# A change to a kernel

A Trainium2 kernel in Tile for eight cores. Each change is traced through the code before it is run; then its result is given, and at the end why.

## The inputs

From the reference program:

~~~python
D_MODEL = 1024
BATCH = 1
SEQ = 2048
DEPTH = 1
HG_HEADS = 8
HG_DK = 128
HG_DV = D_MODEL // HG_HEADS
HG_CHUNK = 64
RET_HEADS = 8
RET_DV = D_MODEL // RET_HEADS
RET_DK = RET_DV // 2
RET_CHUNK = 128
ROPE_BASE = 10000.0
EPS = 1e-6
HG_Q = HG_HEADS * HG_DK
HG_V = HG_HEADS * HG_DV
RET_Q = RET_HEADS * RET_DK
RET_V = RET_HEADS * RET_DV
SPLITS = [HG_Q, HG_Q, HG_V, HG_V, RET_Q, RET_Q, RET_V, RET_V, D_MODEL, D_MODEL]
D_IN = sum(SPLITS)
kernel_name = "hybrid_hgrn2_retention_gated_block"
_drawn_inputs = setup_float32
def setup_float32(seed: int = 0) -> dict:
    key = jax.random.key(0)
    ks = jax.random.split(key, 12)
    f32 = jnp.float32
    x = jax.random.normal(ks[0], (BATCH, SEQ, D_MODEL), f32)
    c = jax.random.normal(ks[1], (BATCH, D_MODEL), f32)
    norm_g = 1.0 + 0.05 * jax.random.normal(ks[2], (DEPTH, D_MODEL), f32)
    w_ada = 0.5 * D_MODEL ** -0.5 * jax.random.normal(ks[3], (DEPTH, D_MODEL, 3 * D_MODEL), f32)
    b_ada = 0.02 * jax.random.normal(ks[4], (DEPTH, 3 * D_MODEL), f32)
    w_in = D_MODEL ** -0.5 * jax.random.normal(ks[5], (DEPTH, D_MODEL, D_IN), f32)
    hg_lb_logits = 0.5 * jax.random.normal(ks[6], (DEPTH + 1, HG_Q), f32)
    hg_norm_g = 1.0 + 0.05 * jax.random.normal(ks[7], (DEPTH, HG_V), f32)
    ret_norm_g = 1.0 + 0.05 * jax.random.normal(ks[8], (DEPTH, RET_V), f32)
    w_out = D_MODEL ** -0.5 * jax.random.normal(ks[9], (DEPTH, D_MODEL, D_MODEL), f32)
    final_g = 1.0 + 0.05 * jax.random.normal(ks[10], (D_MODEL,), f32)
    return {"x": x, "c": c, "norm_g": norm_g, "w_ada": w_ada, "b_ada": b_ada,
            "w_in": w_in, "hg_lb_logits": hg_lb_logits, "hg_norm_g": hg_norm_g,
            "ret_norm_g": ret_norm_g, "w_out": w_out, "final_g": final_g}
def setup_float32(seed=0):
    import zlib
    import numpy as np
    out = dict(_drawn_inputs(seed))
    spreads = {}
    factors = {'norm_g': 4.096, 'b_ada': 3.833, 'hg_lb_logits': 8.0, 'hg_norm_g': 8.0, 'ret_norm_g': 8.0}
    for name, (base, spread) in spreads.items():
        noise = np.random.default_rng([zlib.crc32(name.encode()), seed]).standard_normal(out[name].shape)
        drawn = base * np.exp(spread * noise) if base else spread * noise
        out[name] = __import__('jax').numpy.asarray(drawn.astype(out[name].dtype))
    for name, factor in factors.items():
        out[name] = (out[name] * factor).astype(out[name].dtype)
    return out
def setup_inputs():
    return {k: jnp.asarray(v).astype(jnp.bfloat16) for k, v in setup_float32(0).items()}
~~~

## The kernel

This version passes the check below.

~~~python
import numpy as np
import ml_dtypes
import concourse.bass as bass
from concourse import mybir
BF = mybir.dt.bfloat16
F32 = mybir.dt.float32
U16 = mybir.dt.uint16
A = mybir.AluOpType
AF = mybir.ActivationFunctionType
D, L, P = 1024, 2048, 128
NB, CB = 4, 4
EPS = 1e-6
GROUP = [list(range(8))]
LEVELS = (1, 2, 4, 8, 16, 32, 64)
def input_shard_spec():
    return {"c": (None, ("core_a", "core_b", "hbm")), "w_ada": (None, ("core_a", "core_b", "hbm"), None)}
def _tables():
    pos = np.arange(L, dtype=np.float64)
    inv = 1.0 / (10000.0 ** np.linspace(0.0, 1.0, 32))
    ang = pos[:, None] * inv[None, :]
    cs = np.stack([np.cos(ang), np.sin(ang)])
    cs = cs.reshape(2, 16, P, 32).transpose(2, 0, 1, 3)
    rot = np.zeros((8, P, 2, 16, 2, 32))
    gam = np.zeros((8, P, 1), np.float32)
    i = np.arange(P, dtype=np.float64)
    for h in range(8):
        g = 1.0 - 2.0 ** (-5.0 - h)
        rot[h, :, :, :, 0, :] = cs * (g ** (i + 1))[:, None, None, None]
        rot[h, :, :, :, 1, :] = cs * (g ** -(i + 1) * 64.0 ** -0.5)[:, None, None, None]
        gam[h] = g ** 128
    s = np.arange(P)[:, None]
    masks = np.zeros((P, 7 * 64 + P + P), np.uint16)
    for li, c in enumerate(LEVELS):
        t = np.array([u for u in range(P) if (u // c) % 2 == 1])[None, :]
        masks[:, li * 64:(li + 1) * 64] = (s // (2 * c) == t // (2 * c)) & ((s // c) % 2 == 0)
    masks[:, 448:448 + P] = np.eye(P)
    masks[:, 448 + P:] = s <= np.arange(P)[None, :]
    return (rot.reshape(8, P, 2048).astype(ml_dtypes.bfloat16), gam, masks,
            np.eye(P).astype(ml_dtypes.bfloat16))
def kernel(tc, ins, outs):
    nc = tc.nc
    ET = mybir.EngineType
    with tc.manual_schedule(engines={ET.PE, ET.DVE, ET.Activation, ET.Pool, ET.SP}):
        _kernel(tc, nc, ins, outs[0])
def _kernel(tc, nc, ins, out):
    V, S, G, T = nc.vector, nc.scalar, nc.gpsimd, nc.tensor
    rot_np, gam_np, mask_np, eye_np = _tables()
    rot_d = nc.inline_tensor(rot_np, name="rot_tab")
    gam_d = nc.inline_tensor(gam_np, name="gam_tab")
    mask_d = nc.inline_tensor(mask_np, name="mask_tab")
    eye_d = nc.inline_tensor(eye_np, name="eye_tab")
    with tc.sbuf_pool(name="const", bufs=1) as cp, \
            tc.sbuf_pool(name="work", bufs=2) as wp, \
            tc.psum_pool(name="psum", bufs=2) as pp:
        def ptile(tag, shape=(P, 512), dt=F32, bufs=2):
            return pp.tile(list(shape), dt, tag=tag, name=tag, bufs=bufs)
        def const(name, shape, dt=BF):
            return cp.tile(list(shape), dt, name=name)
        eye = const("eye", [P, P])
        rows = const("rows", [42, P])
        xt = [const(f"xt{j}", [P, D]) for j in range(2)]
        wada = const("wada", [P, 3 * D])
        W = const("W", [P, 8, 1152])
        wout = const("wout", [P, 8, D])
        rot = const("rot", [P, 2, 16, 64])
        gam = const("gam", [P, 1], F32)
        masks = const("masks", [P, 704], U16)
        gnrm = const("gnrm", [P, 2, P])
        fing = const("fing", [P, D])
        mhalf = const("mhalf", [P, 16], F32)
        ones = const("ones", [P, P])
        warm = const("warm", [P, 512])
        mall = const("mall", [P, 8, 16], F32)
        gall = const("gall", [P, 8, 8], F32)
        hTp = [const(f"hTp{j}", [P, 2, 8, 8, 64]) for j in range(2)]
        hT = [hTp[b // 2][:, b % 2] for b in range(NB)]
        mrecv = [const(f"mrecv{j}", [P, 8, P]) for j in range(2)]
        orecv = [const(f"orecv{j}", [P, 8, D]) for j in range(2)]
        csl32 = const("csl32", [P, 3], F32)
        csl = const("csl", [P, 1])
        ccol = const("ccol", [P, 1])
        S.dma_start(out=ccol[:], in_=ins["c"].rearrange("o p -> p o"))
        V.memset(mhalf[:], -0.5)
        S.activation(csl32[:, 2:3], mhalf[:, 0:1], AF.Sigmoid)
        S.dma_start(out=wada[:, 0:2048], in_=ins["w_ada"][0, :, 0:2048])
        pid = nc.sync.partition_id()
        SP = nc.sync
        def load_x(j, h):
            SP.dma_start(out=xt[j][64 * h:64 * h + 64, :],
                         in_=ins["x"][0, bass.ds(pid * 64 + 512 * (2 * j + h), 64), :])
        wi = ins["w_in"][0].rearrange("(k p) n -> p k n", p=P)
        def loadw(dst, src, n):
            SP.dma_start(out=W[:, :, dst:dst + n], in_=wi[:, :, bass.ds(pid * n + src, n)])
        def hold(ap):
            V.memset(ap, 0.0)
        load_x(0, 0)
        load_x(0, 1)
        SP.dma_start(out=eye[:], in_=eye_d[:, :])
        loadw(128, 1024, 128)
        SP.dma_start(out=rows[0:24, :], in_=ins["b_ada"].rearrange("o (k p) -> (o k) p", p=P))
        SP.dma_start(out=rows[24:32, :], in_=ins["norm_g"].rearrange("o (k p) -> (o k) p", p=P))
        SP.dma_start(out=rows[32:34, :], in_=ins["hg_lb_logits"][:, bass.ds(pid * 128, 128)])
        SP.dma_start(out=rows[34:42, :], in_=ins["final_g"].rearrange("(k p) -> k p", p=P))
        loadw(0, 0, 128)
        loadw(256, 2048, 128)
        SP.dma_start(out=wada[:, 2048:3072], in_=ins["w_ada"][0, :, 2048:3072])
        V.memset(warm[:], 0.0)
        V.memset(ones[:], 1.0)
        def dummy(n):
            pw = ptile("st", bufs=1)
            for _ in range(n):
                T.matmul(pw[:], ones[:], warm[:], start=True, stop=True)
        dummy(8)
        S.activation(csl32[:, 0:1], ccol[:], AF.Sigmoid)
        V.tensor_tensor(csl[:], ccol[:], csl32[:, 0:1], A.mult)
        mpart = const("mpart", [P, 24], F32)
        amod = const("amod", [P, 24], F32)
        gate = const("gate", [P, D])
        snd = [const(f"snd{b}", [P, 8, 64]) for b in range(NB)]
        xsq = const("xsq", [P, D])
        xn = [const(f"xn{j}", [P, D]) for j in range(2)]
        xr = const("xr", [P, 8], F32)
        pt = ptile("tr", (P, 1024), BF, 1)
        cc_box = tc.collective(replica_groups=GROUP, sems=15, stream="all",
                               shared_outs=[mall[:], gall[:]] + hT + [t[:] for t in mrecv] + [t[:] for t in orecv])
        cc = cc_box.__enter__()
        def bcast(i, dst, src, pat, kw="repeat"):
            inc = cc.remote_dma_broadcast_einops(dst, src, remote_sem=cc.sems[i], **{kw: pat})
            cc.wait_inc(cc.sems[i], inc, acquire=[dst])
        RP, HP, AP_ = "R p f -> S p R f", "R p k f -> S p k R f", "R p S f -> S p R f"
        pm = ptile("proj")
        for n in range(16):
            T.matmul(pm[:, n:n + 1], wada[:, 128 * n:128 * n + 128], csl[:], start=True, stop=True)
        V.tensor_copy(mpart[:, 0:16], pm[:, 0:16])
        dummy(9)
        bcast(0, mall[:], mpart[:, 0:16], RP)
        def xnorm(j):
            S.activation(xsq[:, 0:640], xt[j][:, 0:640], AF.Square, accum_out=xr[:, 4 * j:4 * j + 1])
            V.tensor_tensor(xsq[:, 640:1024], xt[j][:, 640:1024], xt[j][:, 640:1024], A.mult)
            V.tensor_reduce(xr[:, 4 * j + 1:4 * j + 2], xsq[:, 640:1024], mybir.AxisListType.X, A.add)
        def xscale(j):
            G.tensor_tensor(xr[:, 4 * j + 2:4 * j + 3], xr[:, 4 * j:4 * j + 1], xr[:, 4 * j + 1:4 * j + 2], A.add)
            G.tensor_scalar(xr[:, 4 * j + 2:4 * j + 3], xr[:, 4 * j + 2:4 * j + 3], 1.0 / D, EPS, A.mult, A.add)
            G.tensor_tensor(xr[:, 4 * j + 3:4 * j + 4], xr[:, 4 * j + 2:4 * j + 3], mhalf[:, 0:1], A.pow)
        def xmul(j):
            for h in range(2):
                V.tensor_scalar(xn[j][:, 512 * h:512 * h + 512], xt[j][:, 512 * h:512 * h + 512], xr[:, 4 * j + 3:4 * j + 4], None, A.mult)
        def xtrans(j):
            res = []
            for g in range(2):
                px = ptile("lev", (P, 512), BF)
                for k in range(4):
                    T.transpose(px[:, 128 * k:128 * k + 128], xn[j][:, 512 * g + 128 * k:512 * g + 128 * k + 128], eye[:])
                res.append(px[:].rearrange("p (k h i) -> p k h i", k=4, h=2))
            return res
        cols = const("cols", [P, 42], F32)
        lb = const("lb", [P, 4], F32)
        xnorm(0)
        xscale(0)
        T.transpose(pt[:, 0:42], rows[:], eye[0:42, 0:42])
        V.tensor_copy(cols[:], pt[:, 0:42])
        xmul(0)
        px0 = xtrans(0)
        V.tensor_copy(snd[0][:, 0:4], px0[0][:, :, 0, :])
        bcast(1, hT[0][:, 0:4], snd[0][:, 0:4], HP)
        S.copy(snd[0][:, 4:8], px0[1][:, :, 0, :])
        bcast(2, hT[0][:, 4:8], snd[0][:, 4:8], HP)
        V.tensor_reduce(amod[:, 0:16], mall[:].rearrange("p r f -> p f r"), mybir.AxisListType.X, A.add)
        V.tensor_tensor(amod[:, 0:16], amod[:, 0:16], cols[:, 0:16], A.add)
        V.scalar_tensor_tensor(amod[:, 8:16], amod[:, 8:16], 1.0, cols[:, 24:32], A.add, A.mult)
        for g in range(2):
            S.copy(snd[1][:, 4 * g:4 * g + 4], px0[g][:, :, 1, :])
        hold(W[0:1, 0, 384:385])
        loadw(384, 4096, 64)
        loadw(448, 4608, 64)
        loadw(512, 5120, 128)
        load_x(1, 0)
        load_x(1, 1)
        SP.dma_start(out=masks[:], in_=mask_d[:, :])
        V.tensor_tensor(lb[:, 0:1], cols[:, 32:33], cols[:, 33:34], A.subtract)
        S.activation(lb[:, 1:2], lb[:, 0:1], AF.Sigmoid)
        S.activation(lb[:, 2:3], lb[:, 0:1], AF.Sigmoid, scale=-1.0)
        G.tensor_scalar(lb[:, 3:4], lb[:, 2:3], -1.0, None, A.mult)
        pmg = ptile("o")
        for n in range(8):
            T.matmul(pmg[:, n:n + 1], wada[:, 2048 + 128 * n:2176 + 128 * n], csl[:], start=True, stop=True)
        dummy(8)
        def half(c):
            return slice(64 * (c % 2), 64 * (c % 2) + 64)
        Rbs = [const(f"Rbs{i}", [P, CB, P]) for i in range(2)]
        kTp = const("kTp", [P, CB, P])
        G.memset(kTp[:], 0.0)
        for i in range(2):
            G.memset(Rbs[i][:], 0.0)
        Asb = [const(f"Asb{i}", [P, CB, P]) for i in range(2)]
        qkr = [const(f"qkr{i}", [P, 2, 2, 2, 64]) for i in range(2)]
        for i in range(2):
            G.memset(Asb[i][:], 0.0)
        ofin = [const(f"ofin{j}", [P, D]) for j in range(2)]
        pending = []
        def defer(n, fn):
            pending.append([n, fn])
        def tick():
            for it in pending:
                it[0] -= 1
            ready = [it for it in pending if it[0] <= 0]
            pending[:] = [it for it in pending if it[0] > 0]
            for _, fn in ready:
                fn()
        def flush():
            while pending:
                tick()
        st = [dict() for _ in range(NB)]
        def projT(b, col):
            ps = ptile("proj")
            o4 = ps[:].rearrange("p (r i c) -> p c r i", r=2, c=CB)
            for k in range(8):
                T.matmul(o4, W[:, k, col:col + 128],
                         hT[b][:, k].rearrange("p (c r) i -> p c r i", r=2), start=(k == 0), stop=(k == 7))
                if k == 3:
                    tick()
                    yield None
            tick()
            yield ps
        def projN(b, c, lo, hi):
            ps = ptile("proj")
            for k in range(8):
                T.matmul(ps[:, 0:hi - lo], hT[b][:, k].rearrange("p r i -> p (r i)")[:, 128 * c:128 * c + 128],
                         W[:, k, lo:hi], start=(k == 0), stop=(k == 7))
                if k == 3:
                    tick()
                    yield None
            tick()
            yield ps
        def gen_qf(b):
            d = st[b]
            for ps in projT(b, 128):
                if ps is None:
                    yield
            sg = wp.tile([P, 512], F32, name="sg", bufs=1)
            S.activation(sg[:], ps[:], AF.Sigmoid)
            d["f"] = f = wp.tile([P, P, CB], F32, name="f")
            d["kk"] = kk = wp.tile([P, P, CB], BF, name="kk")
            d["Tf"] = Tf = [f[:]]
            d["Tb"] = Tb = []
            G.tensor_scalar(f[:].rearrange("p t c -> p (t c)"), sg[:], lb[:, 2:3], lb[:, 1:2], A.mult, A.add)
            n = P
            for _ in range(7):
                n //= 2
                tf = wp.tile([P, n, CB], F32, name=f"tf{n}", bufs=(2 if n == 1 else 1))
                pr = Tf[-1].rearrange("p (n two) c -> p n two c", two=2)
                G.tensor_tensor(tf[:], pr[:, :, 0, :], pr[:, :, 1, :], A.mult)
                Tf.append(tf[:])
            defer(1, lambda: V.tensor_scalar(kk[:].rearrange("p t c -> p (t c)"), sg[:], lb[:, 3:4], lb[:, 2:3], A.mult, A.add))
            def tbcopy(i):
                def go():
                    tb = wp.tile([P, P >> i, CB], BF, name=f"tb{P >> i}")
                    S.copy(tb[:], Tf[i])
                    Tb.append(tb[:])
                return go
            for i in range(7):
                defer(2 + i, tbcopy(i))
            yield
            for ps in projT(b, 0):
                if ps is None:
                    yield
            sq = wp.tile([P, 512], BF, name="sq", bufs=1)
            S.activation(sq[:], ps[:], AF.Sigmoid)
            d["q"] = q = wp.tile([P, P, CB], BF, name="q")
            defer(1, lambda: V.tensor_tensor(q[:].rearrange("p t c -> p (t c)"), ps[:], sq[:], A.mult))
            yield
        def gen_v(b):
            d = st[b]
            d["vv"] = vv = wp.tile([P, CB, 384], BF, name="vv")
            m1 = wp.tile([P, CB, 2, 2, 32], BF, name="m1", bufs=1)
            m2 = wp.tile([P, CB, 2, 2, 32], BF, name="m2", bufs=1)
            qkr_ = qkr[b % 2]
            qk = vv[:, :, 128:256].rearrange("p c (a h d) -> p c a h d", a=2, h=2)
            def rotary(c0):
                cc = slice(c0, c0 + 2)
                for hh in range(2):
                    cs = [rot[:, w, CB * b + c0:CB * b + c0 + 2, :].rearrange("p c (a d) -> p c a d", a=2) for w in range(2)]
                    G.tensor_tensor(m1[:, cc, :, hh, :], qk[:, cc, :, hh, :], cs[0], A.mult)
                    G.tensor_tensor(m2[:, cc, :, hh, :], qk[:, cc, :, hh, :], cs[1], A.mult)
                rv_ = qkr_[:, c0 // 2].rearrange("p a c (h d) -> p c a h d", h=2)
                G.tensor_tensor(rv_[:, :, :, 0, :], m1[:, cc, :, 0, :], m2[:, cc, :, 1, :], A.subtract)
                G.tensor_tensor(rv_[:, :, :, 1, :], m1[:, cc, :, 1, :], m2[:, cc, :, 0, :], A.add)
            for c in range(CB):
                for ps in projN(b, c, 256, 640):
                    if ps is None:
                        yield
                S.copy(vv[:, c, :], ps[:, 0:384])
                if c % 2:
                    rotary(c - 1)
                yield
        def gen_g(b):
            d = st[b]
            sz = wp.tile([P, CB, 512], BF, name="sz", bufs=1)
            zz = wp.tile([P, CB, 256], BF, name="zz", bufs=1)
            d["gg"] = gg = wp.tile([P, CB, 256], BF, name="gg")
            def mult_z(c, ps):
                return lambda: V.tensor_tensor(zz[:, c, :], ps[:, 0:256], sz[:, c, 0:256], A.mult)
            def mult_g(c):
                cc = slice(c - 1, c + 1)
                return lambda: V.tensor_tensor(gg[:, cc], zz[:, cc], sz[:, cc, 256:512], A.mult)
            for c in range(CB):
                if b == NB - 1 and c == 3:
                    flush()
                    gated(b, 0)
                    defer(2, lambda: trans_m(b, (0,)))
                for ps in projN(b, c, 640, 1152):
                    if ps is None:
                        yield
                S.activation(sz[:, c, :], ps[:], AF.Sigmoid)
                defer(1, mult_z(c, ps))
                if c % 2:
                    cc = slice(c - 1, c + 1)
                    G.tensor_tensor(sz[:, cc, 256:512], sz[:, cc, 256:512],
                                    gnrm[:].rearrange("p a e -> p (a e)").unsqueeze(1).to_broadcast([P, 2, 256]), A.mult)
                    defer(3, mult_g(c))
                yield
        def gen_att(b):
            d = st[b]
            q, kk, Tf, Tb = d["q"], d["kk"], d["Tf"], d["Tb"]
            qf = q[:].rearrange("p t c -> p (t c)")
            Ab = Asb[b % 2]
            qkr_ = qkr[b % 2]
            qT = wp.tile([P, 2, P], BF, name="qT", bufs=1)
            sc = wp.tile([P, CB, P], BF, name="sc", bufs=1)
            kt = wp.tile([P, CB, P], BF, name="kt", bufs=1)
            def ret_t():
                pq = ptile("tr", (P, 1024), BF, 1)
                for g in range(4):
                    T.transpose(pq[:, 128 * g:128 * g + 128], qkr_[:, g // 2, g % 2].rearrange("p c d -> p (c d)"), eye[:])
                pv = pq[:, 0:512].rearrange("p (n a t) -> p a n t", n=2, a=2)
                S.copy(qT[:], pv[:, 0])
                for c in range(2):
                    S.copy(kTp[half(c)].rearrange("p (n two) t -> p two n t", two=2)[:, c], pv[half(c), 1])
            def ret_s():
                pscr = ptile("lev")
                for c in range(CB):
                    T.matmul(pscr[:, 128 * c:128 * c + 128], kTp[:, c, :], qT[:, c // 2, :], start=True, stop=True)
                V.tensor_tensor(sc[:], pscr[:].rearrange("p (c t) -> p c t", c=CB),
                                masks[:, 576:704].unsqueeze(1).to_broadcast([P, CB, P]), A.mult)
            def ret_u():
                pst = ptile("st", bufs=1)
                for c in range(CB):
                    T.matmul(pst[half(c), 128 * c:128 * c + 128], qkr_[:, c // 2, 1, c % 2, :], d["vv"][:, c, 256:384], start=True, stop=True)
                d["R"] = Rn = wp.tile([P, CB, P], F32, name="Rn")
                d["Rb"] = Rb = Rbs[b % 2]
                for c in range(CB):
                    prev = Rn[half(c), c - 1] if c else (st[b - 1]["R"][half(c), CB - 1] if b else None)
                    new = pst[half(c), 128 * c:128 * c + 128]
                    if prev is None:
                        V.tensor_copy(Rn[half(c + 1), 0], new)
                    else:
                        V.scalar_tensor_tensor(Rn[half(c + 1), c], prev, gam[half(c)], new, A.mult, A.add)
                for c in range(2):
                    S.activation(Rb[half(c + 1)].rearrange("p (n two) t -> p two n t", two=2)[:, c],
                                 Rn[half(c + 1)].rearrange("p (n two) t -> p two n t", two=2)[:, c], AF.Copy, scale=gam[half(c + 1)])
            def intra(lhs, vo):
                po = ptile("o")
                for c in range(CB):
                    T.matmul(po[:, 128 * c:128 * c + 128], lhs(c), d["vv"][:, c, vo:vo + 128], start=(c == 0), stop=False,
                             skip_group_check=True)
                return po
            def inter(po, lhs, key):
                for c in range(CB):
                    if b or c:
                        T.matmul(po[:, 128 * c:128 * c + 128], lhs(c), d[key][:, c - 1] if c else st[b - 1][key][:, CB - 1],
                                 start=False, stop=(c == CB - 1), skip_group_check=True)
            def norms(a, po, step=CB):
                for c0 in range(0, CB, step):
                    cs = slice(c0, c0 + step)
                    for c in range(c0, c0 + step):
                        S.activation(junk[:], po[:, 128 * c:128 * c + 128], AF.Square, accum_out=ss[:, a, c:c + 1])
                    G.tensor_scalar(ss[:, a, cs], ss[:, a, cs], 1.0 / P, EPS, A.mult, A.add)
                    G.tensor_tensor(rs[:, a, cs], ss[:, a, cs], mhalf[:, 0:step], A.pow)
            ss = wp.tile([P, 2, CB], F32, name="ss")
            d["rs"] = rs = wp.tile([P, 2, CB], F32, name="rs")
            junk = wp.tile([P, P], BF, name="junk")
            d["m_"] = wp.tile([P, 2, CB, P], BF, name="m_")
            pd = ptile("lev")
            for c in range(CB):
                T.matmul(pd[:, 128 * c:128 * c + 128], kk[:, :, c], q[:, :, c], start=True, stop=True)
            V.tensor_tensor(qf, qf, Tb[0].rearrange("p t c -> p (t c)"), A.mult)
            V.copy_predicated(Ab[:], masks[:, 448:576].unsqueeze(1).to_broadcast([P, CB, P]),
                              pd[:].rearrange("p (c t) -> p c t", c=CB))
            yield 1
            for li, c2 in enumerate(LEVELS):
                qv = q[:].rearrange("p (n two w) c -> p n two w c", two=2, w=c2)
                kv = kk[:].rearrange("p (n two w) c -> p n two w c", two=2, w=c2)
                nb = 64 // c2
                pl_ = ptile("lev")
                for c in range(CB):
                    T.matmul(pl_[:, 64 * c:64 * c + 64].rearrange("p (n w) -> p n w", w=c2),
                             kk[:, :, c], qv[:, :, 1, :, c], start=True, stop=True)
                tbv = Tb[li].rearrange("p (n two) c -> p n two c", two=2)
                for dst, src in ((qv[:, :, 1], tbv[:, :, 0, :]), (kv[:, :, 0], tbv[:, :, 1, :])):
                    V.tensor_tensor(dst, dst, src.unsqueeze(2).to_broadcast([P, nb, c2, CB]), A.mult)
                Av = Ab[:].rearrange("p c (n two w) -> p c n two w", two=2, w=c2)
                if c2 == 64 or c2 == 1:
                    ov = Av[:, :, 0, 1, :] if c2 == 64 else Av[:, :, :, 1, 0]
                    V.copy_predicated(ov, masks[:, 64 * li:64 * li + 64].unsqueeze(1).to_broadcast([P, CB, 64]),
                                      pl_[:, 0:256].rearrange("p (c t) -> p c t", c=CB))
                else:
                    V.copy_predicated(
                        Av[:, :, :, 1, :],
                        masks[:, 64 * li:64 * li + 64].rearrange("p (n w) -> p n w", w=c2).unsqueeze(1).to_broadcast([P, CB, nb, c2]),
                        pl_[:, 0:256].rearrange("p (c n w) -> p c n w", c=CB, w=c2))
                yield 1
                if b and 2 <= li < 5:
                    if li < 4:
                        gated(b - 1, li - 2)
                    else:
                        trans_m(b - 1, (0, 1))
                        send_m(b - 1)
            pk = ptile("tr", (P, 1024), BF, 1)
            for c in range(CB):
                T.transpose(pk[:, 128 * c:128 * c + 128], kk[:, :, c], eye[:])
            S.copy(kt[:].rearrange("p c d -> p (c d)"), pk[:, 0:512])
            yield 1
            ret_t()
            yield 1
            pst = ptile("st", bufs=1)
            for c in range(CB):
                T.matmul(pst[:, 128 * c:128 * c + 128], kt[:, c, :], d["vv"][:, c, 0:128], start=True, stop=True)
            d["S"] = Sn = wp.tile([P, CB, P], F32, name="Sn")
            d["Sb"] = Sb = wp.tile([P, CB, P], BF, name="Sb")
            for c in range(CB - (b == NB - 1)):
                prev = Sn[:, c - 1] if c else (st[b - 1]["S"][:, CB - 1] if b else None)
                if prev is None:
                    V.tensor_copy(Sn[:, 0], pst[:, 0:128])
                else:
                    V.scalar_tensor_tensor(Sn[:, c], prev, Tf[7][:, 0, c:c + 1], pst[:, 128 * c:128 * c + 128], A.mult, A.add)
            S.copy(Sb[:, 0:CB - 1], Sn[:, 0:CB - 1])
            if b < NB - 1:
                S.copy(Sb[:, CB - 1], Sn[:, CB - 1])
            yield 1
            poA = intra(lambda c: Ab[:, c, :], 0)
            ret_s()
            yield 1.5
            inter(poA, lambda c: q[:, :, c], "Sb")
            ret_u()
            yield 1
            norms(0, poA, 2)
            yield 1
            poB = intra(lambda c: sc[:, c, :], 256)
            yield 0.5
            inter(poB, lambda c: qT[:, c // 2, :], "Rb")
            norms(1, poB, 2)
            yield 1
            d["po"] = (poA, poB)
        def gated(b, h):
            d = st[b]
            m_ = d["m_"]
            for a in range(2):
                for c in (2 * h, 2 * h + 1):
                    V.scalar_tensor_tensor(m_[:, a, c, :], d["po"][a][:, 128 * c:128 * c + 128], d["rs"][:, a, c:c + 1],
                                           d["gg"][:, c, 128 * a:128 * a + 128], A.mult, A.mult)
            V.tensor_tensor(m_[:, 0, 2 * h:2 * h + 2], m_[:, 0, 2 * h:2 * h + 2], m_[:, 1, 2 * h:2 * h + 2], A.add)
        def trans_m(b, hs):
            d = st[b]
            if "mT" not in d:
                d["mT"] = wp.tile([P, 512], BF, name="mT")
            cs = [2 * h + i for h in hs for i in range(2)]
            lo, hi = 128 * cs[0], 128 * cs[-1] + 128
            pmt = ptile("tr", (P, 1024), BF, 1) if hs[0] == 0 else ptile("lev", (P, 512), BF)
            for c in cs:
                T.transpose(pmt[:, 128 * c:128 * c + 128], d["m_"][:, 0, c, :], eye[:])
            S.copy(d["mT"][:, lo:hi], pmt[:, lo:hi])
        def send_m(b):
            mdst = mrecv[b // 2][:, :, 64 * (b % 2):64 * (b % 2) + 64]
            bcast(7 + b, mdst, st[b]["mT"][:].rearrange("p (s f) -> p s f", s=8), AP_, "rearrange")
        def fin_state(blocks, sem):
            j = blocks[0] // 2
            lo, hi = 64 * (blocks[0] % 2), 64 * (blocks[-1] % 2) + 64
            return dict(j=j, lo=lo, hi=hi, blocks=blocks, sem=sem, of=ofin[j], orv=orecv[j][lo:hi],
                        fs=wp.tile([P, 4], F32, name="fs", bufs=3), py=[None, None])
        def fin_mm(F):
            j, hi = F["j"], F["hi"]
            for hh in range(2):
                F["py"][hh] = py = ptile("proj")
                T.matmul(py[0:hi], eye[:, 0:hi], xt[j][:, 512 * hh:512 * hh + 512], start=True, stop=False)
                for k in range(8):
                    T.matmul(py[0:hi], mrecv[j][:, k, 0:hi], wout[:, k, 512 * hh:512 * hh + 512], start=False, stop=(k == 7))
                    if k == 3:
                        tick()
                        yield None
                tick()
                yield hh
        def fin_sq(F, hh):
            lo, hi = F["lo"], F["hi"]
            junk = wp.tile([P, 512], BF, name="fj", bufs=1)
            S.activation(junk[lo:hi], F["py"][hh][lo:hi], AF.Square, accum_out=F["fs"][lo:hi, hh:hh + 1])
        def fin_rstd(F, E):
            lo, hi, fs = F["lo"], F["hi"], F["fs"]
            E.tensor_tensor(fs[lo:hi, 2:3], fs[lo:hi, 0:1], fs[lo:hi, 1:2], A.add)
            E.tensor_scalar(fs[lo:hi, 2:3], fs[lo:hi, 2:3], 1.0 / D, EPS, A.mult, A.add)
            G.tensor_tensor(fs[lo:hi, 3:4], fs[lo:hi, 2:3], mhalf[lo:hi, 0:1], A.pow)
        def fin_send(F):
            lo, hi, j = F["lo"], F["hi"], F["j"]
            bcast(F["sem"], F["orv"], F["of"][lo:hi], RP)
            for b in F["blocks"]:
                SP.dma_start(out=out[0, 512 * b:512 * b + 512, :].rearrange("(r i) d -> i r d", i=64),
                             in_=orecv[j][64 * (b % 2):64 * (b % 2) + 64, :, :])
        class FinT:
            def __init__(self, b):
                self.b, self.lo = b, 64 * (b % 2)
                self.of, self.orv = ofin[1][self.lo:self.lo + 64], orecv[1][self.lo:self.lo + 64]
                self.fs = wp.tile([P, 2], F32, name="fsT")
            def resid(self):
                lo = self.lo
                self.py = ptile("proj")
                for n in range(8):
                    T.matmul(self.py[:, 64 * n:64 * n + 64], xt[1][lo:lo + 64, 128 * n:128 * n + 128], eye[lo:lo + 64, lo:lo + 64],
                             start=(n == 0), stop=False, skip_group_check=True)
            def mm(self, n):
                for k in range(8):
                    T.matmul(self.py[:, 64 * n:64 * n + 64], wout[:, k, 128 * n:128 * n + 128],
                             mrecv[1][:, k, self.lo:self.lo + 64], start=False, stop=(k == 7), skip_group_check=True)
            def evict(self):
                self.sq = wp.tile([P, 8, 64], BF, name="sqT", bufs=1)
                self.yg = wp.tile([P, 8, 64], BF, name="ygT", bufs=1)
                S.activation(self.sq[:].rearrange("p n t -> p (n t)"), self.py[:], AF.Square)
                V.tensor_tensor(self.yg[:], self.py[:].rearrange("p (n t) -> p n t", n=8),
                                cols[:, 34:42].unsqueeze(2).to_broadcast([P, 8, 64]), A.mult)
            def rstd(self):
                ps = ptile("st", bufs=1)
                for n in range(8):
                    T.matmul(ps[self.lo:self.lo + 64, 0:1], self.sq[:, n, :], ones[:, 0:1], start=(n == 0), stop=(n == 7))
                V.tensor_scalar(self.fs[self.lo:self.lo + 64, 0:1], ps[self.lo:self.lo + 64, 0:1], 1.0 / D, EPS, A.mult, A.add)
                G.tensor_tensor(self.fs[self.lo:self.lo + 64, 1:2], self.fs[self.lo:self.lo + 64, 0:1], mhalf[self.lo:self.lo + 64, 0:1], A.pow)
            def trans(self):
                self.pt = ptile("tr", (P, 1024), BF, 1)
                for n in range(8):
                    T.transpose(self.pt[self.lo:self.lo + 64, 128 * n:128 * n + 128], self.yg[:, n, :], eye[:])
            def scale(self):
                V.tensor_scalar(self.of[:, 0:512], self.pt[self.lo:self.lo + 64, 0:512], self.fs[self.lo:self.lo + 64, 1:2], None, A.mult)
                S.activation(self.of[:, 512:1024], self.pt[self.lo:self.lo + 64, 512:1024], AF.Copy, scale=self.fs[self.lo:self.lo + 64, 1:2])
            def send(self, sem, lo=0, hi=D):
                bcast(sem, self.orv[:, :, lo:hi], self.of[:, lo:hi], RP)
            def store(self, lo=0, hi=D):
                SP.dma_start(out=out[0, 512 * self.b:512 * self.b + 512, lo:hi].rearrange("(r i) d -> i r d", i=64),
                             in_=self.orv[:, :, lo:hi])
        def gen_finT(F):
            F.resid()
            for n in range(8):
                F.mm(n)
                if n % 2:
                    tick()
                    yield
            F.evict()
            defer(2, F.rstd)
            defer(2, F.trans)
            defer(3, lambda: (F.scale(), F.send(12), F.store()))
        def gen_fin_early(blocks, sem):
            F = fin_state(blocks, sem)
            lo, hi, of = F["lo"], F["hi"], F["of"]
            yb = wp.tile([P, D], F32, name="yb", bufs=1)
            for hh in fin_mm(F):
                if hh is not None:
                    fin_sq(F, hh)
                    S.copy(yb[lo:hi, 512 * hh:512 * hh + 512], F["py"][hh][lo:hi])
                yield
            fin_rstd(F, G)
            def scale(hh):
                cs = slice(512 * hh, 512 * hh + 512)
                return lambda: S.activation(of[lo:hi, cs], yb[lo:hi, cs], AF.Copy, scale=F["fs"][lo:hi, 3:4])
            def finish():
                V.tensor_tensor(of[lo:hi], of[lo:hi], fing[lo:hi], A.mult)
                fin_send(F)
            defer(2, scale(0))
            defer(2, scale(1))
            defer(3, finish)
        def run(*gens):
            for g in gens:
                for _ in g:
                    pass
            flush()
        def chain(*gens):
            for g in gens:
                yield from g
        def merge(a, b, scale=1.0):
            acc = 0.5
            for w in a:
                acc += w * scale
                if acc < 1.0:
                    tick()
                while acc >= 1.0:
                    if next(b, tick) is tick:
                        tick()
                    acc -= 1.0
            for _ in b:
                pass
            flush()
        def att_all():
            for b, r in enumerate((1.25, 1.25, 1.5, 1.1)):
                for w in gen_att(b):
                    yield w * r
        for k in range(8):
            if k % 3 == 2:
                S.activation(hT[0][:, k], hT[0][:, k], AF.Identity, bias=amod[:, k:k + 1], scale=amod[:, 8 + k:9 + k])
            else:
                V.tensor_scalar(hT[0][:, k], hT[0][:, k], amod[:, 8 + k:9 + k], amod[:, k:k + 1], A.mult, A.add)
        def affine(b):
            for k in range(8):
                V.tensor_scalar(snd[b][:, k, :], snd[b][:, k, :], amod[:, 8 + k:9 + k], amod[:, k:k + 1], A.mult, A.add)
            bcast(b + 2, hT[b], snd[b][:], HP)
        affine(1)
        hold(W[0:1, 0, 640:641])
        SP.dma_start(out=rot[:].rearrange("p a b c -> p (a b c)"), in_=rot_d[bass.ds(pid, 1), :, :].rearrange("o p f -> (o p) f"))
        SP.dma_start(out=gam[:], in_=gam_d[bass.ds(pid, 1), :, :].rearrange("o p f -> (o p) f"))
        loadw(640, 3072, 128)
        loadw(768, 6144, 128)
        loadw(896, 7168, 128)
        loadw(1024, 8192, 128)
        SP.dma_start(out=gnrm[:, 0, :], in_=ins["hg_norm_g"][:, bass.ds(pid * 128, 128)].to_broadcast([P, P]))
        SP.dma_start(out=gnrm[:, 1, :], in_=ins["ret_norm_g"][:, bass.ds(pid * 128, 128)].to_broadcast([P, P]))
        SP.dma_start(out=wout[:], in_=ins["w_out"][0].rearrange("(k p) n -> p k n", p=P))
        SP.dma_start(out=fing[:], in_=ins["final_g"].rearrange("(o n) -> o n", o=1).to_broadcast([P, D]))
        V.tensor_copy(mpart[:, 16:24], pmg[:, 0:8])
        bcast(6, gall[:], mpart[:, 16:24], RP)
        def gen_x1():
            yield
            yield
            yield
            xnorm(1)
            xscale(1)
            yield
            yield
            yield
            V.tensor_reduce(amod[:, 16:24], gall[:].rearrange("p r f -> p f r"), mybir.AxisListType.X, A.add)
            V.tensor_tensor(amod[:, 16:24], amod[:, 16:24], cols[:, 16:24], A.add)
            xmul(1)
            yield
            yield
            px1 = xtrans(1)
            for g in range(2):
                for h in range(2):
                    S.copy(snd[2 + h][:, 4 * g:4 * g + 4], px1[g][:, :, h, :])
            yield
            yield
            affine(2)
            affine(3)
        def gen_gate():
            dg = xsq[:].rearrange("p (k e) -> p k e", k=8)
            for k in range(8):
                V.tensor_scalar(dg[:, k], eye[:], amod[:, 16 + k:17 + k], None, A.mult)
                if k % 2:
                    yield
            yield
            yield
            for h in range(2):
                pg = ptile("o")
                for k in range(4):
                    T.matmul(pg[:, 128 * k:128 * k + 128], ones[:], dg[:, 4 * h + k], start=True, stop=True)
                S.copy(gate[:, 512 * h:512 * h + 512], pg[:])
        def both(a, b):
            for _ in a:
                next(b, None)
                yield
            for _ in b:
                yield
        run(gen_qf(0))
        def gen_wout():
            for k in range(8):
                V.tensor_tensor(wout[:, k, :], wout[:, k, :], gate[:], A.mult)
                yield
                yield
        F2, F3 = FinT(2), FinT(3)
        merge(att_all(), chain(
            both(chain(gen_v(0), gen_qf(1), gen_g(0)), chain(gen_x1(), gen_gate())),
            both(chain(gen_v(1), gen_qf(2), gen_g(1)), gen_wout()),
            chain(gen_v(2), gen_qf(3), gen_fin_early([0, 1], 11), gen_g(2)),
            chain(gen_v(3), gen_finT(F2), gen_g(3))))
        gated(3, 1)
        dummy(8)
        trans_m(3, (1,))
        send_m(3)
        dummy(6)
        F3.resid()
        for n in range(8):
            F3.mm(n)
        F3.evict()
        F3.rstd()
        F3.trans()
        F3.scale()
        for hh in range(2):
            F3.send(13 + hh, 512 * hh, 512 * hh + 512)
        for hh in range(2):
            F3.store(512 * hh, 512 * hh + 512)
        cc_box.__exit__(None, None, None)
~~~

## The check

Each version is built for the chip and then run in the instruction-level simulator with its race detector on. The run must end, and the outputs must be finite and agree with the reference within bounds. A version can fail by a data race, a semaphore race, a deadlock, NaN or inf, wrong values, a read of memory that it has not written, or a refusal by the build. The simulator fills memory that was never written with NaN and refuses most reads of bytes that still belong to an earlier tile. Tile gives a tile its slot at its first write; tiles of one tag take their slots in the order in which the code first writes them, while other ready work may be reordered; a deadlock over slots is found when the kernel is built. The race detector takes semaphore waits and drains, with what follows from them, as order. Queue order serves between TensorE's matmuls and transposes, except in the row-tile case below; on another engine it does not order a compute instruction's write after an earlier compute instruction's read, whatever the distance. It also counts as data races, when nothing orders them, two engines on one PSUM bank and 32-partition quadrant, reads included; two matmuls from different row tiles of one tiling mode into one bank and quadrant; and two Pool instructions in which different Q7 cores both read or both write the same 16 partitions, the cores being counted from each operand's start partition. A wait on an engine's compute instruction covers its earlier compute instructions. Most reads of SBUF or PSUM bytes last written under another tensor's name are refused, padding included.

## Change 1, to the kernel above

~~~diff
--- before.py
+++ after.py
@@ -307,7 +307,6 @@
                 if b == NB - 1 and c == 3:
                     flush()
                     gated(b, 0)
-                    defer(2, lambda: trans_m(b, (0,)))
                 for ps in projN(b, c, 640, 1152):
                     if ps is None:
                         yield
@@ -315,7 +314,7 @@
                 defer(1, mult_z(c, ps))
                 if c % 2:
                     cc = slice(c - 1, c + 1)
-                    G.tensor_tensor(sz[:, cc, 256:512], sz[:, cc, 256:512],
+                    (V if b == NB - 1 and c == 3 else G).tensor_tensor(sz[:, cc, 256:512], sz[:, cc, 256:512],
                                     gnrm[:].rearrange("p a e -> p (a e)").unsqueeze(1).to_broadcast([P, 2, 256]), A.mult)
                     defer(3, mult_g(c))
                 yield
@@ -409,7 +408,7 @@
                         masks[:, 64 * li:64 * li + 64].rearrange("p (n w) -> p n w", w=c2).unsqueeze(1).to_broadcast([P, CB, nb, c2]),
                         pl_[:, 0:256].rearrange("p (c n w) -> p c n w", c=CB, w=c2))
                 yield 1
-                if b and 2 <= li < 5:
+                if b and li in (2, 3, 5):
                     if li < 4:
                         gated(b - 1, li - 2)
                     else:
@@ -419,8 +418,6 @@
             for c in range(CB):
                 T.transpose(pk[:, 128 * c:128 * c + 128], kk[:, :, c], eye[:])
             S.copy(kt[:].rearrange("p c d -> p (c d)"), pk[:, 0:512])
-            yield 1
-            ret_t()
             yield 1
             pst = ptile("st", bufs=1)
             for c in range(CB):
@@ -438,12 +435,14 @@
                 S.copy(Sb[:, CB - 1], Sn[:, CB - 1])
             yield 1
             poA = intra(lambda c: Ab[:, c, :], 0)
-            ret_s()
+            ret_t()
             yield 1.5
             inter(poA, lambda c: q[:, :, c], "Sb")
+            ret_s()
+            yield 1
+            norms(0, poA, 2)
             ret_u()
             yield 1
-            norms(0, poA, 2)
             yield 1
             poB = intra(lambda c: sc[:, c, :], 256)
             yield 0.5
@@ -595,7 +594,8 @@
                 pass
             flush()
         def att_all():
-            for b, r in enumerate((1.25, 1.25, 1.5, 1.1)):
+            yield 3
+            for b, r in enumerate((1.25, 1.25, 1.5, 0.9)):
                 for w in gen_att(b):
                     yield w * r
         for k in range(8):
@@ -664,16 +664,26 @@
                 yield
         run(gen_qf(0))
         def gen_wout():
+            for _ in range(8):
+                yield
             for k in range(8):
                 V.tensor_tensor(wout[:, k, :], wout[:, k, :], gate[:], A.mult)
                 yield
                 yield
+                if k == 4:
+                    for _ in range(8):
+                        yield
         F2, F3 = FinT(2), FinT(3)
+        g = [gen_g(b) for b in range(NB)]
+        def take(it, n):
+            for _ in range(n):
+                yield next(it)
         merge(att_all(), chain(
             both(chain(gen_v(0), gen_qf(1), gen_g(0)), chain(gen_x1(), gen_gate())),
-            both(chain(gen_v(1), gen_qf(2), gen_g(1)), gen_wout()),
-            chain(gen_v(2), gen_qf(3), gen_fin_early([0, 1], 11), gen_g(2)),
-            chain(gen_v(3), gen_finT(F2), gen_g(3))))
+            both(chain(gen_v(1), gen_qf(2), gen_g(1), gen_v(2), gen_qf(3)), gen_wout()),
+            chain(take(g[2], 4), gen_fin_early([0, 1], 11), g[2]),
+            chain(gen_v(3), take(g[3], 6), gen_finT(F2), g[3])))
+        trans_m(3, (0,))
         gated(3, 1)
         dummy(8)
         trans_m(3, (1,))
~~~

### Trace

1. The hunks, in order.
 - `gen_g` loses `defer(2, lambda: trans_m(b, (0,)))` for block 3. This touches `m_`, `mT` and tag `tr`.
 - In `gen_g`, the gnrm product for block 3, c=3 moves from G to V on `sz[:, 2:4, 256:512]`.
 - In `gen_att`, `trans_m`/`send_m` of block b-1 move from li 4 to li 5.
 - `ret_t` moves behind `intra` of poA, `ret_s` behind `inter` of poA, and `norms(0)` ahead of `ret_u`. Tags: `tr`, `lev`, `st`, `o`.
 - `att_all` starts with `yield 3`, and the last rate becomes 0.9.
 - `gen_wout` gains two pauses of 8 yields. `take` splits g[2] at 4 and g[3] at 6. `gen_v(2)` and `gen_qf(3)` join stage 1. `trans_m(3, (0,))` now follows the merge.

2. Step counts of the second stream. `gen_v` yields 8 times, `gen_qf` 4, `gen_g` 8, `gen_fin_early` 4 and `gen_finT` 4. Stage 0 is steps 1-20. Stage 1: v1 21-28, qf2 29-32, g1 33-40, v2 41-48, qf3 49-52. Stage 2: g2 53-56, fin_early 57-60, g2 61-64. Stage 3: v3 65-72, g3 73-78, finT 79-82, g3 83-84. `gen_wout` yields 8+16+8 = 32 times, which fits stage 1's 32 steps.

3. Attention weights. The new order yields 1, seven times 1, 1 (pk), 1 (S), 1.5, 1, 1, 1, 0.5, 1, which is 16 as before. With the leading 3, the blocks span 3-23, 23-43, 43-67 and 67-81.4. Steps done at position w are floor(w+0.5).

4. Does any attention block read a tile before its writer is issued?
 - Block 0 needs vv at 14.25, after 14 steps; v0 ends at 8.
 - Block 1 starts after 23 steps; qf1's last `tbcopy` is eight ticks after step 10, about 18.
 - Block 2 starts at 43; qf2's copies end near 38. Its vv is needed at 56.5 and v2 ends at 48.
 - Block 3 starts at 67; qf3's copies end near 58. Its vv is needed at 75.1 and v3 ends at 72.
 Every `Tb` list has seven entries by then, so no index fails.

5. gg and po for `gated`. Block 0's gg completes by step 23 and is read at 28. Block 1's completes by 43 and is read at 49. Block 2's last `mult_g` is deferred 3 at step 64, so it runs by 67; `gated(2,0)` comes at 67+4*0.9 = 70.6. Each `po` is stored when its generator ends, before the next block begins.

6. Does `gated(3, 0)` run before `d["po"]` exists? It sits at the head of c=3 in g[3], reached on the seventh `next`. `take` consumes six, then finT four, so that head runs in step 83. Attention's last yield leaves acc at 81.9, hence 81 steps done. The following `next` on attention executes `d["po"] = (poA, poB)`, and only then does `for _ in b` run steps 82-84. The key exists, with one whole step to spare.

7. Final projections against their sends. `send_m(1)` is at 43+7*1.5 = 53.5, after exactly 54 steps; fin_early begins at 57. `send_m(2)` is at 67+6.3 = 73.3; finT begins at 79. The `wait_inc(..., acquire=[dst])` in `bcast` precedes both reads. `wout` is multiplied at stage-1 calls 9, 11, 13, 15, 17, 27, 29 and 31, that is up to step 51, before 57. `gate` is written at step 17, before the first product at step 29.

8. Can the `proj` tag (2 slots) deadlock? At step 57, py0 takes the slot of g2's c=0, whose `mult_z` ran at the step 55 tick. The c=1 product runs at the tick in step 57, so py1 at step 59 finds a slot. FinT's py is first written in step 79; g3's c=1 result was read by `mult_z` at step 77, and c=2's is read at the first tick of finT, in step 79. The next `projN`, c=3, follows `evict`. At most two are live each time.

9. Tag `tr` (1 slot). pk and pq are copied out by S immediately, as is pmt. F2.pt is written by a deferred `trans` and read by `scale` one tick later. Both run inside the `flush()` at the head of c=3, since `evict` has just deferred them in the same step; no attention code is left then. The moved `trans_m(3, (0,))` comes after the merge, so its slot has been read out.

10. Tag `o` (2 slots) with the gate tiles. pmg is copied early. poA(0) is issued at 15.5, after 16 steps; both pg tiles are issued in step 17; poB(0) comes at 21.125. Before the change poA came after 14 steps, pg at 17, poB after 18: the same sequence poA, pg0, pg1, poB. pg1 can take pg0's slot once `S.copy` has read it, poA still being held. The language description says slots come from a free pool, and a strict rotation would already have stuck in the unchanged sequence.

11. Tags `st` and `lev`. Each pst is read by V right after its matmuls; rstd's ps likewise. pd, pl_, pscr and px are consumed in the same stretch of code, and attention never ticks inside one. No two owners interleave.

12. Reordering inside `gen_att`. `ret_s` needs kTp and qT, which `ret_t` writes one yield earlier. `poB` needs sc, written before it; `inter(poB)` needs Rb, written by `ret_u` two yields earlier. `norms(0)` reads poA after `inter` finished its group. S or V readers of a bank the PE writes are what the Trainium skill's PSUM page warns of; Tile's tracking serializes engines on one bank. qkr[0] is rewritten by v2 in steps 41-48, block 0's reads ending by 23; qkr[1] by v3 in 65-72, block 1 having ended at 43.

13. Double-buffered work tiles. vv(2) at step 42 replaces vv(0), finished by 23. kk(3), q(3) and tb(3), around 50-58, replace block 1's, finished at 43. tf tiles with one slot are last read by qf2's copies near step 38. sz(3) is first written at 74, sz(2) last read near 67; gg(3) replaces gg(1), read by about 51.

14. The V product: sz and gnrm are bf16 in SBUF, both starting at partition 0, output exactly in place on the first input. The Vector page's quadrant hang needs inputs starting in different quadrants, which is not so here. `mult_g(3)` follows on V under Tile's tracked dependency. `mult_z` reads columns 0:256, which are disjoint.

15. The tail: `trans_m(3, (0,))` creates `mT` and reads `m_[:, 0, 0:2]` from `gated(3, 0)`; `trans_m(3, (1,))` finds the key and writes columns 256:512 before `send_m(3)`. Broadcast indices 0-14 stay single-use. The new name `g` shadows only a loop variable; the inner functions using `g` bind their own. `take` never exhausts its iterator.

16. Weighing: no fault was met. The riskiest new access is `gated(3, 0)` reading `d["po"]` in step 83, closed by six taken yields, four of finT, and 81 steps done when attention ends. The forecast is a pass, with leftover doubt on slot allocation.

Verdict before the run: it passes the check (chance of passing: 88 in 100).

### Result

The version passed the check.

## Why change 1 passed

A near version read memory that it had not written, or went out of bounds:

~~~text
concourse.bass_interp.WorkerFailure: Worker process crashed during simulation: 2 (exit code 1), 4 (exit code 1), 5 (exit code 1), 6 (exit code 1), 8 (exit code 1)
Worker 2 raised RuntimeError: Attempt to read data for sbuf tensor mrecv0_124 (id: 25) accessed memory that's partially uninitialized
(The other workers' errors are in this exception's `raised`, and on stderr.)
~~~

From that version to this one:

~~~diff
--- before.py
+++ after.py
@@ -675,9 +675,13 @@
                         yield
         F2, F3 = FinT(2), FinT(3)
+        g = [gen_g(b) for b in range(NB)]
+        def take(it, n):
+            for _ in range(n):
+                yield next(it)
         merge(att_all(), chain(
             both(chain(gen_v(0), gen_qf(1), gen_g(0)), chain(gen_x1(), gen_gate())),
             both(chain(gen_v(1), gen_qf(2), gen_g(1), gen_v(2), gen_qf(3)), gen_wout()),
-            chain(gen_fin_early([0, 1], 11), gen_g(2)),
-            chain(gen_v(3), gen_finT(F2), gen_g(3))))
+            chain(take(g[2], 4), gen_fin_early([0, 1], 11), g[2]),
+            chain(gen_v(3), take(g[3], 6), gen_finT(F2), g[3])))
         trans_m(3, (0,))
         gated(3, 1)
~~~

The change moves `send_m` for the previous block from level 4 to level 5. For block 1 that is position 43 + 7 × 1.5 = 53.5, so `merge` has run 54 steps of the other stream when the broadcast into `mrecv[0]`, columns 64 to 127, is traced.

`gen_fin_early` multiplies by `mrecv[j][:, k, 0:hi]` with `hi` = 128. `take(g[2], 4)` puts four steps ahead of it, so it starts in step 57, after the send. `acquire=[dst]` then makes its reads wait. As `bcast` calls it, `cc.wait_inc` itself holds no engine: of this core's accesses to the acquired buffer, only those that are traced after it wait for the count.

In the near version `chain(gen_fin_early([0, 1], 11), gen_g(2))` starts in step 53. The matmuls of steps 53 and 54 precede block 1's send, so half of each row is unwritten: the "partially uninitialized" read of `mrecv0_124`.

By the same count the near version's `gen_finT(F2)` starts in step 73, while `send_m(2)` follows 73 steps at 67 + 7 × 0.9 = 73.3. That read of `mrecv[1]` would be early too (not run). `take(g[3], 6)` moves it to step 79.

On a chip. No chip run of this version is shown, and a pass in the simulator leaves that open.

The trace in hindsight. The forecast was right. Step 7 decided it: send after 54 steps, first read in step 57, and 73 against 79 for the later block. One count is false, without effect on the forecast: step 12 puts `ret_u` two yields before `inter(poB)`, where the new code has three (1, 1 and 0.5). Recounting the rest gives the same 16 per block, 32 yields of `gen_wout`, and 81 steps of the other stream done when attention ends, before `gated(3, 0)` in step 83. Step 10 leaned on the slot allocator and on the unchanged order of `poA`, the two gate tiles and `poB`. The pass settles that doubt for the build, along with the `proj` and `tr` counts of steps 8 and 9.

To carry over. When generators that are interleaved by weights are moved, recount the step at which each broadcast and its `acquire=` wait is traced against the first step that reads the destination, because a read of the destination waits for the count only if it is traced later.
